# A change to a kernel

A Trainium2 kernel in raw Bass. Each change is traced through the code before it is run; then its result is given, and at the end why.

## The inputs

From the reference program:

~~~python
D_MODEL = 1024
BATCH = 1
SEQ = 256
DEPTH = 2
GRID_W = 64
CTX_LEN = 256
EPS = 1e-6
M_HEADS = 4
M_DH = D_MODEL // M_HEADS
M_WIDTH = M_HEADS * M_DH
M_CHUNK = 128
A_HEADS = 8
A_DH = D_MODEL // (2 * A_HEADS)
A_WIDTH = A_HEADS * 2 * A_DH
Q_BLOCK = 128
ROPE_BASE = 10000.0
H_WIDTH = D_MODEL
H_EMB = 33
H_FFN = 64
H_DECAY_MIN_PCT = 0.3
H_DECAY_MAX_PCT = 1.5
SHORT_CONV = 3
N_EXPERTS = 32
N_GROUPS = 4
TOPK_GROUPS = 1
TOP_K = 2
D_EXPERT = 512
MOE_BLOCK = 128
IN_SPLITS = (M_WIDTH, M_WIDTH, M_WIDTH, M_WIDTH, 4 * M_HEADS,
             A_WIDTH, A_WIDTH, A_WIDTH,
             H_WIDTH, H_WIDTH, H_WIDTH,
             3 * D_MODEL)
D_IN = sum(IN_SPLITS)
kernel_name = 'hybrid_mlstm_diffattn_hyena_moe_dit'
~~~

The reference program's inputs, by name, type and shape:

~~~text
x: float32 [1, 256, 1024]
c: float32 [1, 1024]
ctx: float32 [1, 256, 1024]
c_ctx: float32 [1024]
mod_w: float32 [2, 1024, 6144]
mod_b: float32 [2, 6144]
norm1_g: float32 [2, 1024]
norm2_g: float32 [2, 1024]
w_in: float32 [2, 1024, 13328]
merge_b: float32 [2, 3072]
m_conv_w: float32 [2, 3, 2048]
m_conv_b: float32 [2, 2048]
m_gate_b: float32 [2, 16]
m_norm_g: float32 [2, 256]
a_qnorm_g: float32 [2, 64]
a_knorm_g: float32 [2, 64]
a_lambda: float32 [2, 4, 64]
a_subln_g: float32 [2, 128]
h_conv_w: float32 [2, 3, 3072]
h_conv_b: float32 [2, 3072]
h_ffn_w1: float32 [2, 33, 64]
h_ffn_b1: float32 [2, 64]
h_ffn_w2: float32 [2, 64, 64]
h_ffn_b2: float32 [2, 64]
h_ffn_w3: float32 [2, 64, 2048]
h_freq: float32 [2, 64]
h_decay: float32 [2, 2048]
h_bias: float32 [2, 1024]
w_br_m: float32 [2, 1024, 1024]
w_br_a: float32 [2, 1024, 1024]
w_br_h: float32 [2, 1024, 1024]
w_out: float32 [2, 1024, 1024]
router_w: float32 [1024, 32]
router_b: float32 [32]
e_w1: float32 [2, 32, 1024, 512]
e_w3: float32 [2, 32, 1024, 512]
e_w2: float32 [2, 32, 512, 1024]
~~~

## The kernel

This version passes the check below. Parts that the changes do not touch are left out, as marked.

~~~python
import math
from contextlib import ExitStack, contextmanager
import numpy as np
import concourse.bass as bass
from concourse import mybir
P = 128
D = 1024
KC = D // P
SEQ = 256
NTOK = 2 * SEQ
DEPTH = 2
EPS = 1e-6
# ... lines 13 to 16 left out
H_EMB, H_FFN = 33, 64
# ... lines 18 to 29 left out
LN_EXP = "natural_log_exp_and_others"
C_N1, C_N2, C_MB = 0, 8, 16
C_MCW, C_MCB = 40, 88
C_HCW, C_HCB, C_HBIAS = 104, 176, 200
C_QG, C_KG, C_SUB, C_MN = 208, 209, 210, 211
C_FREQ, C_FB1, C_FB2, C_GB = 213, 214, 215, 216
N_COLS = 217
SH1, SC1, G1, SH2, SC2, G2 = (8 * i for i in range(6))
# ... lines 38 to 48 left out
class Early:
# ... lines 50 to 52 left out
    def issue(self, sp, i, dst, src):
        sp.dma_start(dst, src).then_inc(self.sems[i], 16)
        self.counts[i] += 16
    def wait(self, eng, i):
        eng.wait_ge(self.sems[i], self.counts[i])
# ... lines 58 to 60 left out
class Ahead:
    def __init__(self, nc, name):
        self.rounded, self.split, self.done = (nc.alloc_semaphore(f"{name}_{what}") for what in ("rounded", "split", "done"))
class Transfers:
# ... lines 65 to 67 left out
    def issue(self, sp, i, dst, src):
        sp.dma_start(dst, src).then_inc(self.sems[i], 16)
        self.counts[i] += 16
    def wait(self, eng, i):
        eng.wait_ge(self.sems[i], self.counts[i])
class Chain:
# ... lines 74 to 78 left out
    def wait(self):
        self.eng.wait_ge(self.sem, self.base + self.n)
class Core:
    def __init__(self, A):
        self.A = A
# ... lines 84 to 96 left out
    for _ in range(n):
# ... lines 98 to 105 left out
def round_off(act, hi, raw):
    return act.activation(hi, raw, ACT.Copy)
def remainder(v, lo, raw, hi):
    return v.tensor_tensor(lo, raw, hi.bitcast(F32), ALU.subtract)
def split_accumulate(pe, out, lhs, rhs, n, before=None):
# ... lines 111 to 135 left out
def round_ahead(act, K, branch, ahead, part):
    s, raw, (hi, lo) = part_ahead(K, branch, part)
    act.wait_ge(K.early.sems[s], K.early.counts[s])
    round_off(act, hi, raw).then_inc(ahead.rounded, 1)
def split_ahead(v, K, branch, ahead, part):
    s, raw, (hi, lo) = part_ahead(K, branch, part)
    v.wait_ge(ahead.rounded, part + 1)
    remainder(v, lo, raw, hi).then_inc(ahead.split, 1)
# ... lines 144 to 165 left out
def attention_tile(K, l, u, s):
    return K.ring(s), K.A["d_wa"][l, bass.ds(u, 1)].rearrange("a p n -> p (a n)")
def mlstm_tile(K, l, n):
    return K.f(64 + 8 * (n % 2), 2048), K.A["d_wml"][l, n // 4:n // 4 + 1, :, n % 4 * 2048:n % 4 * 2048 + 2048].rearrange("a p n -> p (a n)")
FIRST_TILES, FIRST_CH, COPIES = 4, 4, 16
def first_mod_tile(K, u):
    return K.f((48, 104, 88, 32)[u], KC * FIRST_CH * P), K.A["d_modfirst"][u:u + 1].rearrange("a p n -> p (a n)")
def later_mod_tile(K, n, s, branch):
    return K.f((108 if branch else 104) + 8 * s, 2 * D), K.A["d_modlater"][n:n + 1].rearrange("a p n -> p (a n)")
def next_mod_tile(K, n):
# ... lines 176 to 194 stand in the diff
                 (K.rot, K.A["d_rot"]), (K.before, K.A["d_before"]), (K.iota, K.A["d_iota"]),
                 (K.lam4, K.A["d_lam4"]), (K.pidx, K.A["d_pidx"])]
    for dst, src in constants:
        K.first.issue(sp, 6, dst, src)
def filter_consts(K, l):
# ... lines 200 to 206 stand in the diff
    first = l == 0
    names = ("consts_in", "late_consts_in", "ones_set", "tanh_done", "silu_done", "modulated", "rows_copied", "mod_turned", "mod_step", "layer_done", "sin_in", "sin_done",
             "decay_done", "taps_made", "taps_summed", "rn_step", "spectra_done", "copied", "last_copied", "chain", "acts", "hidden", "x_squared", "x_paired", "x_summed", "rooted",
             "scaled", "act_shifted", "dve_shifted", "h_rounded", "h_split")
    with stage(nc, *names) as (consts_in, late_consts_in, ones_set, tanh_done, silu_done, modulated, rows_copied, mod_turned, mod_step, layer_done, sin_in, sin_done,
# ... lines 212 to 218 stand in the diff
        arg = K.f(120, SEQ)[0:H_FFN, :]
        turns_i = K.i(121, SEQ)[0:H_FFN, :]
        turns = K.f(122, SEQ)[0:H_FFN, :]
        hid = K.f(123, SEQ)[0:H_FFN, :]
        hid_all, w3_all = K.f(124, P), K.f(182, 2 * D)
        row_tile = lambda tt: slice(tt * H_FFN, tt * H_FFN + H_FFN)
        fix = K.f(125, SEQ)[0:H_FFN, :]
        decay = [K.f(126, 512), K.f(128, 512)]
        taps = K.f(130, 2 * 2 * D).rearrange("p (t n) -> p t n", t=2)
        taps2 = K.f(146, 2 * 2 * D).rearrange("p (t n) -> p t n", t=2)
        sums = K.f(104, 2 * 2 * D).rearrange("p (t n) -> p t n", t=2)
        pieces = [(tt, n) for n in (2, 3, 0, 1) for tt in range(2)]
        spectrum = lambda q: (q // 4, q // 2 % 2, q % 2)
        spectrum_bank = lambda q: K.ps[:, (1, 2, 3, 4, 5, 7)[q % 6], :]
        two_pi_hi = 6.28125
        cT, th = (K.f(kib, KC * 2).rearrange("p (k s) -> p k s", s=2) for kib in (163, 163.25))
        sil = K.f(164, KC * 2 * COPIES).rearrange("p (k n) -> p k n", k=KC)
        rows = K.f(166, 512)
        two_pi_lo = 2 * math.pi - two_pi_hi
        K.mix_ahead = following = Ahead(nc, f"hyena{l}")
        granule = lambda j: K.ring(0).rearrange("p (j k c) -> p j k c", j=3, k=KC)[:, j]
        first_granule = lambda j: halves(K, 124 + 8 * j, 128 + 8 * j, KC * P, KC)
        @block.sync
        def _(sp):
            if first:
                load_first(sp, K)
            for s in range(2):
                K.early.issue(sp, s, *hyena_tile(K, l, s, s))
            if first:
                load_constants(sp, K)
            else:
                K.early.hand_over(sp, 3, consts_in)
                sp.sem_inc(late_consts_in, 16)
            if first:
                K.first.wait(sp, 6)
            if not first:
                sp.wait_ge(consts_in, 16)
                sp.wait_ge(late_consts_in, 16)
            clear_left(sp)
        @block.tensor
        def _(pe):
            def modulate(u):
                K.first.wait(pe, 1 + u)
                w = first_mod_tile(K, u)[0].rearrange("p (k c) -> p k c", k=KC)
                for k in range(KC):
                    for j in range(FIRST_CH):
                        last = pe.matmul(K.ps[32 * j:32 * j + 32, 6, u * P:u * P + P], sil[:, k, :], w[:, k, j * P:j * P + P],
                                         start=(k == 0), stop=(k == KC - 1))
                last.then_inc(modulated, 1)
            def turn_modulation():
                pe.wait_ge(rows_copied, 1)
                for u in range(FIRST_TILES):
                    last = pe.transpose(K.ps[:, 0, u * P:u * P + P], rows[:, u * P:u * P + P], K.ident)
                last.then_inc(mod_turned, 1)
            def sum_squares(n):
                for k in range(n):
                    if n == KC:
                        pe.wait_ge(x_squared, k + 1)
                    last = pe.matmul(total, K.ones, K.H[:, k, :], start=(k == 0), stop=(k == n - 1))
                last.then_inc(x_summed, 1)
            def spectra(q):
                cs, ft, half = spectrum(q)
                if q >= 6:
                    pe.wait_ge(copied, q - 5)
                last = accumulate(pe, spectrum_bank(q), lambda t: K.dft[:, cs, t, ft * P:ft * P + P],
                                  lambda t: sums[:, t, cs * D + half * 512:cs * D + half * 512 + 512], 2)
                last.then_inc(spectra_done, 1)
            if first:
                K.first.wait(pe, 9)
            else:
                pe.wait_ge(consts_in, 16)
            pe.matmul(K.ps[0:H_FFN, 0, 0:SEQ], w1, zT, start=True, stop=True).then_inc(layer_done, 1)
            if not first:
                sum_squares(KC)
            pe.wait_ge(sin_done, 1)
            pe.matmul(K.ps[0:H_FFN, 1, 0:SEQ], w2, hid, start=True, stop=True).then_inc(layer_done, 1)
            if first:
                K.first.wait(pe, 7)
            else:
                pe.wait_ge(late_consts_in, 16)
            pe.wait_ge(sin_done, 3)
            for m, (tt, n) in enumerate(pieces):
                if m >= 4:
                    pe.wait_ge(taps_made, m - 3)
# ... lines 303 to 311 left out
            pe.wait_ge(rn_step, 3)
            pe.wait_ge(rooted, 1)
            if first:
                K.first.wait(pe, 11)
            for q in range(2):
                spectra(q)
            if first:
                modulate(3)
                K.first.wait(pe, 10)
# ... lines 321 to 323 left out
            pe.wait_ge(rn_step, 5)
# ... lines 325 to 332 left out
        def _(v):
# ... lines 334 to 348 left out
            for i, b in enumerate((C_FB1, C_FB2)):
# ... lines 350 to 360 left out
                for op, bound, turn in ((ALU.is_gt, math.pi, -2 * math.pi), (ALU.is_lt, -math.pi, 2 * math.pi)):
# ... lines 362 to 364 left out
                    ch.wait()
                v.tensor_scalar(arg, arg, 3.1415925, -3.1415925, ALU.min, ALU.max).then_inc(sin_in, 1)
                if i == 0:
# ... lines 368 to 370 left out
                    v.wait_ge(sin_done, 1)
            if first:
                K.first.wait(v, 7)
                magnitudes()
                v.wait_ge(x_squared, KC)
                v.tensor_tensor(K.H[:, 0:4, :], K.H[:, 0:4, :], K.H[:, 4:8, :], ALU.add).then_inc(x_paired, 1)
            for m, (tt, n) in enumerate(pieces):
                v.wait_ge(decay_done, m + 1)
                v.wait_ge(hidden, m + 1)
                v.tensor_tensor(taps[:, tt, n * 512:n * 512 + 512], K.ps[:, 2 + m % 4, :], decay[m % 2], ALU.mult).then_inc(taps_made, 1)
            v.wait_ge(acts, 2)
            v.wait_ge(taps_made, 8)
            if first:
                v.wait_ge(modulated, 2)
            v.memset(taps[0:1, 0, D:2 * D], 0.0).then_inc(rn_step, 1)
            v.wait_ge(rn_step, 1)
            v.tensor_tensor(sums[:, :, 0:D], taps[:, :, 0:D], taps[:, :, D:2 * D], ALU.add).then_inc(rn_step, 1)
            v.tensor_tensor(sums[:, :, D:2 * D], taps[:, :, 0:D], taps[:, :, D:2 * D], ALU.subtract).then_inc(rn_step, 1)
            v.wait_ge(rooted, 2)
            for k in range(KC):
                v.tensor_tensor(raw[:, k, :], K.X[:, k, :], rstd, ALU.mult).then_inc(scaled, 1)
            v.wait_ge(acts, 4)
            v.tensor_tensor(taps2[:, 0, :], taps2[:, 0, :], taps2[:, 1, :], ALU.add).then_inc(rn_step, 1)
            v.wait_ge(rn_step, 4)
            v.tensor_tensor(taps2[:, 0, 0:D], taps2[:, 0, 0:D], taps2[:, 0, D:2 * D], ALU.add).then_inc(rn_step, 1)
            if first:
                v.wait_ge(mod_turned, 1)
                v.tensor_copy(K.mod[:, SH1:SC1 + KC, :], K.ps[:, 0, :].rearrange("p (c s n) -> p c s n", s=2, n=COPIES)[:, :, :, 0]).then_inc(mod_step, 1)
                v.wait_ge(mod_step, 1)
                K.first.wait(v, 10)
                for s in range(2):
                    v.tensor_tensor(K.mod[:, SH1:SC1 + KC, s], K.mod[:, SH1:SC1 + KC, s], K.modb[:, SH1:SC1 + KC], ALU.add).then_inc(mod_step, 1)
                v.wait_ge(mod_step, 3)
                for s in range(2):
                    v.scalar_tensor_tensor(out=K.gain[:, 0, 0, :, s], in0=K.mod[:, SC1:SC1 + KC, s], scalar=1.0,
                                           in1=K.cols[:, 0, C_N1:C_N1 + KC], op0=ALU.add, op1=ALU.mult).then_inc(mod_step, 1)
                v.wait_ge(mod_step, 5)
                v.wait_ge(ones_set, 2 + DEPTH)
            v.wait_ge(scaled, KC)
            for k in range(1, KC, 2):
                for s in range(2):
                    t = slice(s * SEQ, s * SEQ + SEQ)
                    v.tensor_scalar(raw[:, k, t], raw[:, k, t], K.gain[:, l, 0, k, s:s + 1], K.mod[:, 48 * l + SH1 + k, s:s + 1],
                                    ALU.mult, ALU.add).then_inc(dve_shifted, 1)
            v.wait_ge(dve_shifted, KC)
            def rest(k):
                v.wait_ge(h_rounded, k + 1)
                remainder(v, K.Hlo[:, k, :], raw[:, k, :], K.Hhi[:, k, :]).then_inc(h_split, 1)
            for k in range(4):
                rest(k)
            def granule_rest(j):
                v.wait_ge(following.rounded, j + 1)
                remainder(v, first_granule(j)[1], granule(j), first_granule(j)[0]).then_inc(following.split, 1)
            granule_rest(0)
            for k in range(4, 6):
                rest(k)
            v.wait_ge(taps_summed, 1)
            v.tensor_copy(K.rn, K.ps[:, 6, :].rearrange("p (c n) -> p c n", n=64)[:, :, 0]).then_inc(rn_step, 1)
            for q in range(6, 8):
                cs, ft, half = spectrum(q)
                rest(q)
                v.wait_ge(spectra_done, q + 1)
                v.tensor_copy(K.spec[:, cs, ft, half * 512:half * 512 + 512], spectrum_bank(q)).then_inc(last_copied, 1)
            granule_rest(1)
            v.wait_ge(last_copied, 2)
            v.wait_ge(h_split, KC)
        @block.scalar
        def _(act):
            def square():
# ... lines 440 to 445 stand in the diff
                square()
            act.wait_ge(sin_in, 1)
            act.activation(hid, arg, ACT.Sin).then_inc(sin_done, 1)
            if first:
                K.first.wait(act, 5)
                square()
            act.wait_ge(sin_in, 2)
            for tt in range(2):
                act.activation(hid_all[row_tile(tt), :], arg[:, tt * P:tt * P + P], ACT.Sin).then_inc(sin_done, 1)
            act.preload_act_table_set(LN_EXP)
            if first:
                K.first.wait(act, 9)
            act.wait_ge(chain, delta_step)
            def keep(q):
                cs, ft, half = spectrum(q)
                act.wait_ge(spectra_done, q + 1)
                act.activation(K.spec[:, cs, ft, half * 512:half * 512 + 512], spectrum_bank(q), ACT.Copy).then_inc(copied, 1)
            def square_taps(d):
                act.wait_ge(taps_made, 4 + 4 * d)
                for tt in range(2):
                    c = slice((1 - d) * D, (2 - d) * D)
                    act.activation(taps2[:, tt, c], taps[:, tt, c], ACT.Square).then_inc(acts, 1)
            for m, (tt, n) in enumerate(pieces):
                if m >= 2:
                    act.wait_ge(taps_made, m - 1)
                act.activation(decay[m % 2], delta[:, n * 512:n * 512 + 512], ACT.Exp, scale=neg_t[:, tt:tt + 1]).then_inc(decay_done, 1)
            square_taps(0)
            act.wait_ge(x_summed, 1)
            act.activation(rstd, total, ACT.Ln, scale=1.0 / D, bias=K.eps).then_inc(rooted, 1)
            act.wait_ge(rooted, 1)
            act.activation(rstd, rstd, ACT.Exp, scale=-0.5).then_inc(rooted, 1)
            square_taps(1)
            act.wait_ge(rn_step, 3)
            for q in range(2):
                keep(q)
            if first:
                act.wait_ge(modulated, FIRST_TILES)
                act.activation(rows, K.ps[:, 6, :], ACT.Copy).then_inc(rows_copied, 1)
            def shift(k):
                act.wait_ge(scaled, k + 1)
                if first:
                    act.wait_ge(mod_step, 5)
                for s in range(2):
                    t = slice(s * SEQ, s * SEQ + SEQ)
                    act.activation(raw[:, k, t], raw[:, k, t], ACT.Identity, scale=K.gain[:, l, 0, k, s:s + 1],
                                   bias=K.mod[:, 48 * l + SH1 + k, s:s + 1]).then_inc(act_shifted, 1)
            def round_(k):
                if k % 2:
                    act.wait_ge(dve_shifted, k + 1)
                else:
                    act.wait_ge(act_shifted, k + 2)
                round_off(act, K.Hhi[:, k, :], raw[:, k, :]).then_inc(h_rounded, 1)
            def round_granule(j):
                K.early.wait(act, 0)
                round_off(act, first_granule(j)[0], granule(j)).then_inc(following.rounded, 1)
            shift(0)
            shift(2)
            for k in range(KC):
                round_(k)
                if k % 2 == 0 and k + 4 < KC:
                    shift(k + 4)
                if k % 2:
                    keep(2 + k // 2)
                if k == 3:
                    round_granule(0)
            round_granule(1)
            act.wait_ge(rn_step, 6)
            act.activation(K.rn, K.rn, ACT.Ln, bias=K.eps).then_inc(acts, 1)
            act.wait_ge(acts, 5)
            act.activation(K.rn, K.rn, ACT.Exp, scale=-0.5).then_inc(acts, 1)
            act.wait_ge(copied, 6)
            act.wait_ge(acts, 6)
def stage_hyena(nc, K, l):
    t0, ns = spans(l)
    nt = ns * SEQ
    names = ("tile_in0", "tile_in1", "tile_used", "projected", "centred", "convolved", "z_ready", "z_turned",
             "z_copied", "analysed", "mixed", "synthesised", "descaled", "unit_out", "chain", "w_rounded", "w_split", "cond_in", "cond_tanh", "cond_ready", "mod_in0", "mod_in1", "modulated")
    with stage(nc, *names) as (tile_in0, tile_in1, tile_used, projected, centred, convolved, z_ready, z_turned,
                               z_copied, analysed, mixed, synthesised, descaled, unit_out, chain, w_rounded,
                               w_split, cond_in, cond_tanh, cond_ready, mod_in0, mod_in1, modulated), nc.Block() as block:
        mod_in = [mod_in0, mod_in1]
        cond, cond_th = K.f(60, D), K.f(56, D)
        mod_steps = [(2 * u, 2 * u + 1) for u in range(KC - 3)] + [(10, 11, 12), (13, 14, 15)] if l == 0 else []
        tile_in = [tile_in0, tile_in1]
        K.merge_ahead = ahead = Ahead(nc, f"merge{l}2")
        granules_ahead = K.mix_ahead
        raw = [K.ring(s).rearrange("p (j k c) -> p j k c", j=3, k=KC) for s in range(2)]
# ... lines 533 to 552 left out
        def _(sp):
# ... lines 554 to 560 left out
            if l == 0:
# ... lines 562 to 569 left out
                for u, tiles in enumerate(mod_steps):
# ... lines 571 to 575 left out
                    for n in tiles:
                        sp.wait_ge(modulated, 2 * n + 2)
                        if n + 2 < 2 * KC:
                            mod_tile(n + 2)
            else:
                prefetch(sp, KC, load, lambda u: sp.wait_ge(w_split, u * 3 + 3), K.early, tile_in)
# ... lines 582 to 639 left out
        def _(act):
# ... lines 641 to 656 left out
            def centre(u, s, j):
# ... lines 658 to 664 left out
                act.activation(out, projection(j, s), ACT.Identity, scale=K.cols[:, l, bass.ds(col, 1)],
                               bias=K.cols[:, l, bass.ds(u + (C_HCB + 8 * j), 1)]).then_inc(centred, 1)
# ... lines 667 to 700 left out
        def _(v):
# ... lines 702 to 711 left out
            def convolve(ch, u, s, j):
                src, dst = seqs(projection(j, s)), seqs((x0[s], x1, vv)[j])
# ... lines 714 to 724 left out
            def mix(ch, u, s):
                v.wait_ge(analysed, u + 1)
                v.wait_ge(synthesised, u)
                taps = lambda cs: K.spec[:, cs, :, bass.ds(u * P, P)].rearrange("p f (s c) -> p f s c", s=1).to_broadcast([P, 2, ns, P])
# ... lines 729 to 792 left out
def stage_merge(nc, K, l, branch, first):
# ... lines 794 to 796 left out
    with stage(nc, "tile_in0", "tile_in1", "cond_in", "cond_tanh", "cond_ready", "mod_in0", "mod_in1", "modulated", "mod_step", "first_rounded", "gate_split", "w_rounded", "w_split", "y_rounded", "y_split", "projected", "tanh_done", "gated",
# ... lines 798 to 803 left out
        K.mix_ahead = following = Ahead(nc, f"mix{l}{branch}")
# ... lines 805 to 808 left out
        raw = [merge_raw(K, s) for s in range(2)]
# ... lines 810 to 813 left out
        th = [K.f((104 if branch else 194) + 2 * s, nt) for s in range(2)]
# ... lines 815 to 817 left out
        granule = K.f(64, KC * P)
# ... lines 819 to 888 left out
        def _(act):
# ... lines 890 to 903 left out
            def unit(u, s, more=True):
                act.wait_ge(projected, u * 2 + 1)
                act.wait_ge(merged, u + 1)
                act.activation(th[s], K.ps[:, bank(s, 0), 0:nt], ACT.Tanh, scale=0.5,
                               bias=K.half_mb[:, l, bass.ds(u + 8 * branch, 1)]).then_inc(tanh_done, 1)
# ... lines 909 to 1017 left out
def stage_out(nc, K, l):
    t0, ns = spans(l)
    nt = ns * SEQ
    with stage(nc, "tile_in0", "tile_in1", "projected", "added", "squared", "summed", "w_rounded", "w_split", "y_rounded",
# ... lines 1022 to 1024 left out
        raw = [K.ring(s, KC * 256).rearrange("p (k c) -> p k c", k=KC) for s in range(2)]
# ... lines 1026 to 1030 left out
        def _(sp):
            def load(u, s):
                sp.dma_start(*out_tile(K, l, u, s)).then_inc(tile_in[s], 16)
            prefetch(sp, KC // 2, load, lambda u: sp.wait_ge(w_split, u + 1), K.early, tile_in)
            sp.wait_ge(projected, 2)
            sp.wait_ge(y_split, KC)
            for dst, src in moe_consts(K, l):
                K.early.issue(sp, 3, dst, src)
            for n, (dst, src) in enumerate(expert_tiles(K, l, 0, 0)):
                K.early.issue(sp, n // 2, dst, src)
            clear_left(sp)
        @block.tensor
        def _(pe):
            pe.sem_inc(added, 4 * ns)
            for u in range(KC // 2):
                s = u % 2
                w_hi, w_lo = weights_of(u)
                pe.wait_ge(w_split, u + 1)
                for c in range(2):
                    pe.wait_ge(added, (u * 2 + c + 1) * ns)
                    split_accumulate(pe, K.ps[:, 2 * s + c, 0:nt],
                                     lambda k: (w_hi[:, k, c * P:c * P + P], w_lo[:, k, c * P:c * P + P]),
                                     lambda k: (y_hi[:, k, t0:], y_lo[:, k, t0:]), KC,
                                     (lambda k: pe.wait_ge(y_split, k + 1)) if u == c == 0 else None).then_inc(projected, 1)
            for k in range(KC):
                pe.wait_ge(squared, k + 1)
                last = pe.matmul(K.ps[:, 4, t0:], K.ones, K.H[:, k, t0:], start=(k == 0), stop=(k == KC - 1))
            last.then_inc(summed, 1)
        @block.scalar
        def _(act):
            def weights(u):
                s = u % 2
                act.wait_ge(tile_in[s], u // 2 * 16 + 16)
                if u == 0:
                    act.sem_inc(w_rounded, 1)
                    return
                if u >= 2:
                    act.wait_ge(projected, 2 * u - 2)
                round_off(act, W[s][0], raw[s]).then_inc(w_rounded, 1)
            weights(0)
            for k in range(KC):
                round_off(act, y_hi[:, k, t0:], K.Y[:, k, t0:]).then_inc(y_rounded, 1)
            weights(1)
            for u in range(KC // 2):
                for c in range(2):
                    act.wait_ge(added, (u * 2 + c + 5) * ns)
                    act.activation(K.H[:, u * 2 + c, t0:], K.X[:, u * 2 + c, t0:], ACT.Square).then_inc(squared, 1)
                if u + 2 < KC // 2:
                    weights(u + 2)
            act.wait_ge(squared, KC)
        @block.vector
        def _(v):
            def weights(u):
                v.wait_ge(w_rounded, u + 1)
                if u == 0:
                    v.wait_ge(tile_ahead.split, 1)
                    v.sem_inc(w_split, 1)
                    return
                remainder(v, W[u % 2][1], raw[u % 2], W[u % 2][0]).then_inc(w_split, 1)
            weights(0)
            for k in range(KC):
                v.wait_ge(y_rounded, k + 1)
                remainder(v, y_lo[:, k, t0:], K.Y[:, k, t0:], y_hi[:, k, t0:]).then_inc(y_split, 1)
            weights(1)
            def tile(u, s):
                for c in range(2):
                    v.wait_ge(projected, u * 2 + c + 1)
                    for q in range(2 - ns, 2):
                        x = K.X[:, bass.ds(u * 2 + c, 1), q * SEQ:q * SEQ + SEQ].rearrange("p a t -> p (a t)")
                        v.scalar_tensor_tensor(out=x, in0=K.ps[:, 2 * s + c, q * SEQ - t0:q * SEQ - t0 + SEQ],
                                               scalar=K.mod[:, bass.ds(u * 2 + (48 * l + G1 + c), 1), q:q + 1].rearrange("p a b -> p (a b)"),
                                               in1=x, op0=ALU.mult, op1=ALU.add).then_inc(added, 1)
                if u + 2 < KC // 2:
                    weights(u + 2)
            for u in range(KC // 2):
                tile(u, u % 2)
            v.wait_ge(added, ns * (KC + 4))
def stage_attention(nc, K, l):
# ... lines 1109 to 1117 left out
    with stage(nc, *names) as (consts_in, tile_in0, tile_in1, lam_step, lam_sum, q_projected, k_projected, v_projected,
# ... lines 1119 to 1122 left out
        raw = [K.ring(s).rearrange("p (j k c) -> p j k c", j=3, k=KC) for s in range(2)]
        K.merge_ahead = ahead = Ahead(nc, f"merge{l}1")
# ... lines 1125 to 1147 left out
        def _(sp):
            sp.dma_start(rope, K.A["d_rope"]).then_inc(consts_in, 16)
            def load(u, s):
                sp.dma_start(*attention_tile(K, l, u, s)).then_inc(tile_in[s], 16)
            prefetch(sp, KC, load, lambda u: sp.wait_ge(w_split, u * 3 + 3), K.early, tile_in)
            for s in range(2):
                sp.wait_ge(w_split, (KC - 2 + s) * 3 + 3)
                K.early.issue(sp, s, *merge_tile(K, l, 1, s, s))
            sp.wait_ge(consts_in, 16)
            clear_left(sp)
# ... lines 1158 to 1285 left out
            def square(u, j):
                act.wait_ge((q_projected, k_projected)[j], u + 1)
                act.activation(sq[j][:, starts[j]:], K.ps[:, j, starts[j]:], ACT.Square).then_inc(squared, 1)
# ... lines 1289 to 1456 left out
        raw = [K.f(64 + 4 * n, KC * P) for n in range(4)]
# ... lines 1458 to 1460 left out
        first = [t0, t0, 0, 0]
        th = K.f(194, NTOK)
# ... lines 1463 to 1466 left out
        K.merge_ahead = ahead = Ahead(nc, f"merge{l}0")
# ... lines 1468 to 1470 left out
        B, A, M, E, zero = (a[0:36, :] for a in (B_all, A_all, M_all, E_all, zero_all))
# ... lines 1472 to 1490 left out
        def _(sp):
            for n in range(2):
                K.early.hand_over(sp, n, raw_in[n])
            sp.dma_start(sel, K.A["d_sel"]).then_inc(masks_in, 16)
            sp.dma_start(K.masks, K.A["d_masks"]).then_inc(masks_in, 16)
            for n in range(2, TOTAL // 2):
                sp.wait_ge(w_split, 2 * n - 2)
                sp.dma_start(*mlstm_tile(K, l, n)).then_inc(raw_in[n % 2], 16)
            sp.wait_ge(w_split, TOTAL)
            K.early.issue(sp, 0, *merge_tile(K, l, 0, 0, 0))
            sp.wait_ge(o_projected, 2 * M_HEADS)
            K.early.issue(sp, 1, *merge_tile(K, l, 0, 1, 1))
            sp.wait_ge(masks_in, 32)
            clear_left(sp)
        @block.tensor
        def _(pe):
            def granule(h, i, chunks=KC):
                g = h * GN + i
                pe.wait_ge(w_split, g + 1)
                shape = lambda a: a.rearrange("p (k c) -> p k c", k=chunks)
                return shape(W_hi[g % RING]), shape(W_lo[g % RING])
# ... lines 1512 to 1885 left out
def stage_moe(nc, K, l):
# ... lines 1887 to 1889 left out
    A = TOP_K * nt
    SC = A // P
    S = SLOT // 2
    HF = D_EXP // 2
# ... lines 1894 to 1900 left out
    with stage(nc, *names) as (rooted, scaled, normed, h_split, slots_ready, rows_made, rows_copied, diags, w_ready, pt_ready, y_rounded, y_split, consts_in, logits, logits_copied, logits_turned, exped, routed, counted, h_turned,
# ... lines 1902 to 1908 left out
        w1, w3, w2 = ([expert_tiles(K, l, 0, s)[i][0] for s in range(2)] for i in range(3))
        xg = [K.f(16 + 2 * s, KC * S).rearrange("p (k t) -> p k t", k=KC) for s in range(2)]
        th = [K.f(20 + s, HF) for s in range(2)]
# ... lines 1912 to 1947 left out
        def keep(v, s, r):
            return v.tensor_copy(ys[:, :, bass.ds(r, S)].rearrange("p (h m) t -> p m h t", h=2),
                                 K.ps[:, 4 * s + 3, :].rearrange("p (m h t) -> p m h t", m=4, h=2))
        with nc.Block() as block:
# ... lines 1952 to 1954 left out
            total = K.ps[:, 4, t0:NTOK]
            rstd = K.f(base + (14 if l == 0 else 8), nt)
# ... lines 1957 to 1978 left out
            def _(sp):
                K.early.hand_over(sp, 3, consts_in)
                K.early.hand_over(sp, 0, up_in[0][0])
                sp.sem_inc(up_in[0][1], 16)
                K.early.hand_over(sp, 1, w2_in0)
                for i in range(3 - ns):
                    load_up(sp, 1, 1, i)
                if ns == 1:
                    load_down(sp, 1, 1)
                clear_left(sp)
# ... lines 1989 to 2048 left out
            def _(act):
                act.preload_act_table_set(LN_EXP)
                act.activation(rstd, total, ACT.Ln, scale=1.0 / D, bias=K.eps).then_inc(rooted, 1)
                act.wait_ge(rooted, 1)
                act.activation(rstd, rstd, ACT.Exp, scale=-0.5).then_inc(rooted, 1)
                for k in range(KC):
                    act.wait_ge(scaled, k + 1)
                    for s in range(2 - ns, 2):
                        t = slice(s * SEQ, s * SEQ + SEQ)
                        act.activation(K.H[:, k, t], K.H[:, k, t], ACT.Identity, scale=K.gain[:, l, 1, k, s:s + 1],
                                       bias=K.mod[:, 48 * l + SH2 + k, s:s + 1]).then_inc(normed, 1)
                act.wait_ge(logits, 1)
                if ns == 2:
                    act.activation(logit_rows, K.ps[:, 4, 0:P], ACT.Copy).then_inc(logits_copied, 1)
                    act.wait_ge(logits_turned, 1)
                    act.activation(s_, K.ps[:, 5, 0:P].rearrange("p (t e) -> p t e", t=T), ACT.Exp, scale=-1.0).then_inc(exped, 1)
                else:
                    act.activation(s_, K.ps[:, 4:4 + T, 0:32], ACT.Exp, scale=-1.0).then_inc(exped, 1)
                for m, n in enumerate(turns):
                    act.wait_ge(h_turned, m + 1)
                    i, d = place(n)
                    act.activation(h_hi[:, i, d], turn_bank(n), ACT.Copy).then_inc(h_copied, 1)
                for n in range(KC * A // 512):
                    d, c = n % KC, n // KC
                    act.wait_ge(sorted_, n + 1)
                    act.activation(xs[:, d, c * 512:c * 512 + 512], K.ps[:, 4 + n % 4, :], ACT.Copy).then_inc(gathered, 1)
                act.wait_ge(gathered, KC * A // 512)
# ... lines 2076 to 2339 left out
        with nc.Block() as block:
            y_hi, y_lo = (K.r(kib, SC * D).rearrange("p (c d) -> p c d", c=SC) for kib in (104, 136))
            pt = K.r(32, SC * nt).rearrange("p (c t) -> p c t", c=SC)
            rows = K.f(48, 4 * nt).rearrange("p (r t) -> p r t", r=4)
# ... lines 2344 to 2348 left out
            def _(sp):
                if l + 1 < DEPTH:
                    for dst, src in filter_consts(K, l + 1):
                        K.early.issue(sp, 3, dst, src)
# ... lines 2353 to 2421 left out
            def _(act):
                for r in range(4):
                    act.wait_ge(rows_made, r + 1)
                    act.activation(rows[:, r, :], K.ps[:, 2 + r, 0:nt], ACT.Copy).then_inc(rows_copied, 1)
                for n in range(2 * SC):
                    act.wait_ge(y_turned, n + 1)
                    act.wait_ge(w_ready, n // 2 + 1)
                    act.activation(y_hi[:, n // 2, n % 2 * 512:n % 2 * 512 + 512], K.ps[:, n % 2, :], ACT.Copy,
                                   scale=w_slot[:, n // 2:n // 2 + 1]).then_inc(y_rounded, 1)
# ... lines 2431 to 2433 left out
        def _(sp):
            sp.dma_start(K.A["outT"], K.X[:, :, SEQ:]).then_inc(result_out, 16)
            sp.wait_ge(result_out, 16)
            clear_left(sp)
def build(nc, A):
    K = Core(A)
    LEFT.clear()
    with ExitStack() as ctx:
        sb = lambda n, s, d=F32: ctx.enter_context(nc.sbuf_tensor(n, s, d))
        arena_at = -(-nc.sbuf_base // 32) * 32
        low, high = sb("low_arena", [P, CUT * 256]), sb("high_arena", [P, (200 - CUT) * 256])
        rounded = {}
# ... lines 2446 to 2453 left out
        K.f, K.r = place, rounded_at
        K.i = lambda kib, n: place(kib, n).bitcast(I32)
        K.ring = lambda s, n=3072: place(64 + 12 * s, n)
        chunked = lambda kib: K.f(kib, KC * NTOK).rearrange("p (k t) -> p k t", k=KC)
        K.X, K.H, K.Y, K.YB = chunked(0), chunked(16), chunked(32), chunked(48)
        K.dft = K.f(172, 4 * 2 * SEQ).rearrange("p (c t n) -> p c t n", c=4, t=2)
        K.spec = K.f(180, 2 * 2 * D).rearrange("p (c f n) -> p c f n", c=2, f=2)
        K.neg_m = K.f(132, 8 * NTOK).rearrange("p (r t) -> p r t", r=8)
        K.gate_cols = K.f(148, 2 * 4 * 36).rearrange("p (j t r) -> p j t r", j=2, t=4)
        K.masks = K.f(150, 2 * 2 * SEQ).rearrange("p (d b t) -> p d b t", d=2, b=2)
        K.hs = K.f(154, 4 * D).rearrange("p (t h c) -> p t h c", t=4, h=M_HEADS)
        K.og = K.YB
        K.Hhi, K.Hlo = (K.r(kib, KC * NTOK).rearrange("p (k t) -> p k t", k=KC) for kib in (16, 88))
# ... lines 2467 to 2470 left out
        before = sb("before", [P, P]); K.before = before[:, :]
        iota = sb("iota", [P, 32]); K.iota = iota[:, :]
        cols = sb("cols", [P, DEPTH * N_COLS]); K.cols = cols[:, :].rearrange("p (l n) -> p l n", l=DEPTH)
        mod = sb("mod", [P, DEPTH * 48 * 2]); K.mod = mod[:, :].rearrange("p (j s) -> p j s", s=2)
        gain = sb("gain", [P, DEPTH * 2 * KC * 2]); K.gain = gain[:, :].rearrange("p (l h k s) -> p l h k s", l=DEPTH, h=2, s=2)
        hmb = sb("half_mb", [P, DEPTH * 24]); K.half_mb = hmb[:, :].rearrange("p (l n) -> p l n", l=DEPTH)
        rn = sb("rn", [P, KC]); K.rn = rn[:, :]
        modb = sb("modb", [P, DEPTH * 48]); K.modb = modb[:, :]
        eps = sb("eps", [P, 1]); K.eps = eps[:, :]
# ... lines 2480 to 2483 left out
        ps = ctx.enter_context(nc.psum_tensor("ps", [P, 8, 512], F32))
        K.ps = ps[:, :, :]
        K.early = Early(nc, 4)
        K.first = Transfers(nc, "first_in", 12)
# ... lines 2488 to 2537 left out
def lay_out(inp):
    g = {k: np.asarray(v) for k, v in inp.items()}
    f = np.float32
    A = {"d_" + k: v for k, v in tables().items()}
# ... lines 2542 to 2549 left out
    cols = np.zeros((DEPTH, P, N_COLS), f)
    for l in range(DEPTH):
# ... lines 2552 to 2557 left out
        c[:, C_HCW:C_HCW + 72] = g["h_conv_w"][l].reshape(-1, P).T
        c[:, C_HCB:C_HCB + 24] = g["h_conv_b"][l].reshape(-1, P).T
        c[:, C_HBIAS:C_HBIAS + 8] = g["h_bias"][l].reshape(-1, P).T
        c[:, C_QG] = np.concatenate([g["a_qnorm_g"][l]] * 2)
        c[:, C_KG] = np.concatenate([g["a_knorm_g"][l]] * 2)
        c[:, C_SUB] = g["a_subln_g"][l]
        c[:, C_MN:C_MN + 2] = g["m_norm_g"][l].reshape(2, P).T
        c[0:H_FFN, C_FREQ] = g["h_freq"][l]
        c[0:H_FFN, C_FB1] = g["h_ffn_b1"][l]
        c[0:H_FFN, C_FB2] = g["h_ffn_b2"][l]
        for row, src in ((0, 0), (32, 8), (64, 4), (96, 12)):
# ... lines 2569 to 2575 stand in the diff
    w = g["w_in"].reshape(DEPTH, KC, P, -1)
    pick = lambda at, n: w[..., at:at + n]
    slab = lambda parts: np.concatenate(parts, -1).transpose(0, 2, 1, 3).reshape(DEPTH, P, -1)
    q0, k0, v0, o0, g0 = (i * D for i in range(5))
    aq, ak, av = (4 * D + 16 + i * D for i in range(3))
    gates = 4 * D + 16 + 6 * D
    wm = []
    for b, name in enumerate(("w_br_m", "w_br_a", "w_br_h")):
        wb = g[name].reshape(DEPTH, KC, P, D)
        wm.append(np.stack([slab([wb[..., m * P:m * P + P], pick(gates + b * D + m * P, P)]) for m in range(KC)], 1))
    A["d_wm"] = np.stack(wm, 1)
    wo = g["w_out"].reshape(DEPTH, KC, P, D)
    A["d_wo"] = np.stack([slab([wo[..., m * 256:m * 256 + 256]]) for m in range(KC // 2)], 1)
    beside = lambda at, n=P: slab([pick(at, n)])
    A["d_wa"] = np.stack([np.concatenate([beside(at + h * P) for at in (av, aq, ak)], -1) for h in range(A_HEADS)], 1)
    A["d_wml"] = np.stack([np.concatenate([beside(at + h * 256 + c * P) for at in (q0, k0) for c in range(2)]
# ... lines 2592 to 2596 left out
        A[name] = g[name].reshape(DEPTH, N_EXP, chunks, P, -1).transpose(0, 1, 3, 2, 4).reshape(DEPTH, N_EXP, P, -1)
# ... lines 2598 to 2611 left out
~~~

## The check

Each version is built for the chip and then run in the instruction-level simulator with its race detector on. The run must end, and the outputs must be finite and agree with the reference within bounds. A version can fail by a data race, a semaphore race, a deadlock, NaN or inf, wrong values, a read of memory that it has not written, or a refusal by the build. The simulator fills memory that was never written with NaN and refuses most reads of bytes that still belong to an earlier tile. The race detector takes semaphore waits and drains, with what follows from them, as order. Queue order serves between TensorE's matmuls and transposes, except in the row-tile case below; on another engine it does not order a compute instruction's write after an earlier compute instruction's read, whatever the distance. It also counts as data races, when nothing orders them, two engines on one PSUM bank and 32-partition quadrant, reads included; two matmuls from different row tiles of one tiling mode into one bank and quadrant; and two Pool instructions in which different Q7 cores both read or both write the same 16 partitions, the cores being counted from each operand's start partition. A wait on an engine's compute instruction covers its earlier compute instructions. Most reads of SBUF or PSUM bytes last written under another tensor's name are refused, padding included.

## Change 1, to the kernel above

~~~diff
--- before.py
+++ after.py
@@ -176,19 +176,20 @@
     return K.f(32 + 8 * (n % 2), 2 * D), K.A["d_modlater"][3 * KC + n:3 * KC + n + 1].rearrange("a p n -> p (a n)")
 def spans(l):
     return (0, 2) if l < DEPTH - 1 else (SEQ, 1)
+def load_small(act, K):
+    K.first.issue(act, 0, K.f(163, KC * 2), K.A["cT"])
+    for dst, src in filter_consts(K, 0)[:4]:
+        K.first.issue(act, 9, dst, src)
+    K.first.issue(act, 8, K.cols, K.A["d_cols"])
 def load_first(sp, K):
-    K.first.issue(sp, 0, K.f(163, KC * 2), K.A["cT"])
-    for dst, src in filter_consts(K, 0)[:4]:
-        K.first.issue(sp, 9, dst, src)
-    K.first.issue(sp, 8, K.cols, K.A["d_cols"])
     K.first.issue(sp, 5, K.X[:, :, :], K.A["xT"])
-    for dst, src in filter_consts(K, 0)[4:7]:
+    for dst, src in filter_consts(K, 0)[4:6]:
         K.first.issue(sp, 7, dst, src)
     for dst, src in ((K.modb, K.A["d_modb"]), (K.ident, K.A["d_ident"])):
         K.first.issue(sp, 10, dst, src)
     for u in range(3):
         K.first.issue(sp, 1 + u, *first_mod_tile(K, u))
-    K.first.issue(sp, 11, *filter_consts(K, 0)[7])
+    K.first.issue(sp, 11, *filter_consts(K, 0)[6])
     K.first.issue(sp, 4, *first_mod_tile(K, 3))
 def load_constants(sp, K):
     constants = [(K.group64, K.A["d_group64"]),
@@ -200,7 +201,7 @@
     A = K.A
     return [(K.f(180, SEQ)[0:H_EMB, :], A["d_zT"]), (K.f(181, H_FFN)[0:H_EMB, :], A["d_fw1"][l]),
             (K.f(181.25, H_FFN)[0:H_FFN, :], A["d_fw2"][l]), (K.f(181.5, 2), A["d_negt"]),
-            (K.f(182, 2 * D)[0:H_FFN, :], A["d_fw3"][l]), (K.f(182, 2 * D)[H_FFN:2 * H_FFN, :], A["d_fw3"][l]),
+            (K.f(182, 2 * D), A["d_fw3"][l]),
             (K.f(190, 2 * D), A["d_delta"][l]),
             (K.dft, A["d_dft"])]
 def stage_norm_filter(nc, K, l):
@@ -212,7 +213,7 @@
                                decay_done, taps_made, taps_summed, rn_step, spectra_done, copied, last_copied, chain, acts, hidden, x_squared, x_paired, x_summed, rooted,
                                scaled, act_shifted, dve_shifted, h_rounded, h_split), nc.Block() as block:
         raw = K.YB
-        zT, w1, w2, neg_t, _, _, delta, _ = (dst for dst, _ in filter_consts(K, l))
+        zT, w1, w2, neg_t, _, delta, _ = (dst for dst, _ in filter_consts(K, l))
         delta_step = 19 if first else 10
         total = K.ps[:, 7, :]
         rstd = K.f(198, NTOK)
@@ -440,6 +441,7 @@
                 for k in range(KC):
                     act.activation(K.H[:, k, :], K.X[:, k, :], ACT.Square).then_inc(x_squared, 1)
             if first:
+                load_small(act, K)
                 K.first.wait(act, 0)
                 act.activation(th, cT, ACT.Tanh, scale=0.5).then_inc(tanh_done, 1)
             else:
@@ -2569,7 +2571,7 @@
             c[row:row + 4, C_GB] = g["m_gate_b"][l][src:src + 4]
     A["d_cols"] = cols.transpose(1, 0, 2)
     A["d_lam4"] = g["a_lambda"].transpose(2, 0, 1)
-    A["d_fw1"], A["d_fw2"], A["d_fw3"], A["d_delta"] = g["h_ffn_w1"], g["h_ffn_w2"], g["h_ffn_w3"], np.broadcast_to(
+    A["d_fw1"], A["d_fw2"], A["d_fw3"], A["d_delta"] = g["h_ffn_w1"], g["h_ffn_w2"], np.concatenate([g["h_ffn_w3"]] * 2, 1), np.broadcast_to(
         g["h_decay"].reshape(DEPTH, 1, 2 * D), (DEPTH, P, 2 * D))
     hyena = g["w_in"][:, :, 4 * D + 16 + 3 * D:4 * D + 16 + 6 * D].reshape(DEPTH, KC, P, 3, KC, P)
     A["d_wh"] = hyena.transpose(0, 4, 2, 3, 1, 5).reshape(DEPTH, KC, P, KC * 3 * P)
~~~

### Trace

1. The diff, hunk by hunk.
 - Hunk 1: a new `load_small(act, K)` takes over transfers 0 (`cT` into K.f(163, 16)), 9 (four filter constants) and 8 (`K.cols`). `load_first` loses them, and its slices become [4:6] and [6].
 - Hunk 2: `filter_consts` has seven entries instead of eight; one full-height `d_fw3` copy replaces two 64-row copies.
 - Hunk 3: the unpacking in `stage_norm_filter` has one fewer underscore.
 - Hunk 4: the scalar body calls `load_small(act, K)` when `first`, ahead of `K.first.wait(act, 0)`.
 - Hunk 5: `d_fw3` on the host is the weight concatenated with itself along axis 1.

2. Do the indices of the shorter list agree? The entries are 0 zT, 1 fw1, 2 fw2, 3 negt, 4 fw3, 5 delta, 6 dft. `[:4]` gives zT, w1, w2, neg_t on transfer 9. `[4:6]` gives fw3 and delta on transfer 7, and `[6]` gives dft on transfer 11. The unpacking `zT, w1, w2, neg_t, _, delta, _` has seven names, with delta sixth. All consistent.

3. Shapes of fw3. `h_ffn_w3` is taken per layer as [64, 2048] by the old code, since `d_fw3[l]` filled 64 partitions of 2*D columns. Concatenating two copies along axis 1 of [2, 64, 2048] gives [2, 128, 2048], so `d_fw3[l]` is [128, 2048] against `K.f(182, 2 * D)`, which is [128, 2048]. Rows 0 to 63 and 64 to 127 hold the same weights, as before. `w3_all` is the same K.f(182, 2 * D). The MoE stage issues the whole list on `K.early` slot 3, and that count follows the number of entries: seven times 16 instead of eight. `hand_over` is left out, but `issue` keeps the count, so nothing printed depends on the eight.

4. Can the scalar queue issue these DMAs? The Trainium skill's DMA page says DMAs issued from ACT are HWDGE, like those from SP; no cast or accumulate is involved. Each transfer number keeps its own semaphore, and all increments of 0, 8 and 9 now come from one queue. Waits for full counts (16, 16, 64) would cover all the data. Legal, provided the waits carry those counts.

5. Which values do the waits carry? `Transfers.wait` is `eng.wait_ge(self.sems[i], self.counts[i])`, and `issue` does `self.counts[i] += 16`. The counts are Python numbers, read while the body of the waiting engine is being traced, not when the chip runs. So a wait is right only if the matching `issue` call was made earlier in Python. In the passing code that held because `load_first(sp, K)` is in the `@block.sync` body, which stands first.

6. Bodies in `stage_norm_filter` stand in the order `@block.sync`, `@block.tensor`, the vector body `_(v)`, then `@block.scalar`. The new `load_small(act, K)` is in the last. Running the counts by hand through the first layer:
 - sync body: counts[5]=16, counts[7]=32, counts[10]=32, counts[1..3]=16 each, counts[11]=16, counts[4]=16, and counts[6] by the constants. counts[0], counts[8] and counts[9] are untouched. `K.first = Transfers(nc, "first_in", 12)` is newly made in `build`; its initialiser is left out, but counts start at zero for `+= 16` to match the semaphores.
 - tensor body: `K.first.wait(pe, 9)` emits `wait_ge(sems[9], 0)`, which is met at once. In the old version it was 64.
 - scalar body: after `load_small`, counts[0]=16, counts[9]=64, counts[8]=16; so `K.first.wait(act, 0)` and `K.first.wait(act, 9)` are right on this engine.

7. What does the PE do after the empty wait? The next line is `pe.matmul(K.ps[0:H_FFN, 0, 0:SEQ], w1, zT, ...)`. It is the first PE instruction of the first stage, and the printed lines put no other wait in front of it. It reads K.f(180, 256) rows 0 to 32 and K.f(181, 64) rows 0 to 32. Those bytes are written by the ACT-issued DMAs of transfer 9. No semaphore joins the two. The DMA page gives the completion semaphore as what shows that data has landed, and about 2 µs fixed per transfer; the matmul can start at once.

8. Is there another path that could order them? The PE's later `pe.wait_ge(sin_done, 1)` comes after this matmul, and `sin_in` depends on `layer_done`, the matmul's own increment. `sin_in` therefore cannot serve as an earlier fence. `w2` is read in the second matmul after `sin_done` 1. ACT increments that without having reached `K.first.wait(act, 9)`, which stands after the Sin activations, so that read is uncovered on this path as well.

9. The vector body has the same exposure: any `K.first.wait(v, 8)` or `(v, 9)` in the left-out lines 334 to 348 would also carry zero, as that body is traced before the scalar one. These lines are not printed, and the finding does not need them. Waits 7, 10, 11 and 1 to 5 still carry full counts, since their issues stay in the sync body.

10. Could the builder defer the bodies and trace the scalar one before the tensor one? The printed code offers nothing for that; the helper relies on textual order, with issue before wait. This remains the one point that could rescue the version.

11. How does it show? The matmul's read and the DMA's write of K.f(180) and K.f(181) are unordered, certain on every schedule. The read would also meet bytes still filled with NaN, so NaN or an unwritten-read report is possible, but both follow from the same missing order, and the race detector is on. Nothing in the w3 change competes with this. The forecast is a data race between the transfer-9 DMAs and the first PE matmul.

Verdict before the run: it fails with a data race (chance of passing: 10 in 100).

### Result

The version read memory that it had not written, or went out of bounds.

~~~text
RuntimeError: Attempt to read data for sbuf tensor high_arena (id: 7) accessed memory that's uninitialized
~~~

## Trying a fix

Steps 5 to 7 found it: `K.first.wait(pe, 9)` is traced before `load_small`, carries 0, and the first matmul reads `zT` and `w1` at K.f(180) and K.f(181), likely the unwritten `high_arena` bytes of the message. Counts 0, 8 and 9 must stand before the tensor body is traced.

~~~diff
--- before.py
+++ after.py
@@ -178,9 +178,11 @@
     return (0, 2) if l < DEPTH - 1 else (SEQ, 1)
 def load_small(act, K):
-    K.first.issue(act, 0, K.f(163, KC * 2), K.A["cT"])
+    act.dma_start(K.f(163, KC * 2), K.A["cT"]).then_inc(K.first.sems[0], 16)
     for dst, src in filter_consts(K, 0)[:4]:
-        K.first.issue(act, 9, dst, src)
-    K.first.issue(act, 8, K.cols, K.A["d_cols"])
+        act.dma_start(dst, src).then_inc(K.first.sems[9], 16)
+    act.dma_start(K.cols, K.A["d_cols"]).then_inc(K.first.sems[8], 16)
 def load_first(sp, K):
+    for i, n in ((0, 1), (9, 4), (8, 1)):
+        K.first.counts[i] += 16 * n
     K.first.issue(sp, 5, K.X[:, :, :], K.A["xT"])
     for dst, src in filter_consts(K, 0)[4:6]:
~~~

`load_first` runs in the sync body, traced first, so waits on 0, 9 and 8 in every later body carry 16, 64 and 16, equal to the six increments that `load_small` still issues from ACT. ACT issues them before its first wait, so no cycle arises. The totals are now kept by hand but agree. The remaining risk is a second fault in left-out lines, such as the handling of the seven-entry list. Chance of passing: 88 in 100.

The patched version passed the check.

The pass confirms that full counts before the tensor body is traced close the fault; the patched version was not run on a chip. The patch cures it and gives up nothing of the change: ACT still issues transfers 0, 8 and 9, and the single `d_fw3` copy stays. The total of 4 for transfer 9 is now kept by hand beside `[:4]`. No run tested the wait on 8 alone. Before the run it was said that counts 0, 8 and 9 must all stand before the tensor body is traced, which asks too much. Of these, the printed tensor body waits only on 9. Count 0 was already right in change 1, since its one printed wait is in the scalar body after `load_small`, and whether an earlier body waits on 8 rests on left-out lines.

## Why change 1 failed

The deciding rule comes from the code of `issue` and `wait`: a wait carries the count that stands when its line is traced, so the count must be raised earlier in Python, whichever engine issues the DMA. Before the change `load_first(sp, K)` did both in the sync body, traced first. A chip would be harmed too: the Trainium skill's DMA page says data has landed only at the full semaphore count, so the matmul could take stale bytes.

The trace in hindsight. Steps 5 to 7 reach the real cause, and the patched version, which restores only the counts, supports them. Step 11 went wrong: it wrote that "NaN or an unwritten-read report is possible" and yet forecast a data race, assuming without a check that the race detector speaks first. Its own step 7 pointed the other way: the matmul is the first PE instruction of the first stage, behind an empty wait. The check lists a read of memory that the version has not written as a failure of its own.

Step 8 says that the second matmul's read of `w2` is uncovered as well; no run shows it alone, and step 9's point about vector waits rests on left-out lines. Step 10's doubt is answered by the runs: had the scalar body been traced before the tensor one, the wait would have carried 64 and the counts set in `load_first` would have cured nothing.

To carry over. When issues that raise a Python-side count move to another engine's body, check that the count is raised before each line that takes it in a wait is traced, in that body or in another. If the emptied wait guards the first read of fresh memory, weigh an unwritten-read report as well as a race; here it was what the run reported.
